# Final RMS norm and output path reworked: per-token sums, PE transposes, token-major stores

A Trainium2 kernel in raw Bass, reviewed for correctness before it was run.

## The reference

~~~python
import math
import jax, jax.numpy as jnp
from jax import lax
import numpy as np
D_MODEL = 2048
BATCH = 1
SEQ = 256
DEPTH = 1
N_META = 16
D_FF = 5632
EPS = 1e-6
HG_HEADS = 12
HG_DK = 128
HG_DV = 128
HG_K = HG_HEADS * HG_DK
HG_WIDTH = HG_HEADS * HG_DV
HG_CHUNK = 64
S5_GROUP = 16
S5_GROUPS = 32
S5_WIDTH = S5_GROUP * S5_GROUPS
S5_STATE = 64
DT_MIN = 1e-3
DT_MAX = 1e-1
IN_COLS = 3 * HG_K + HG_WIDTH + S5_WIDTH + 2 * D_MODEL
kernel_name = "hybrid_hgrn2_s5_macaron_meta"
def _rms_norm(x, g):
    xf = x.astype(jnp.float32)
    y = xf * lax.rsqrt(jnp.mean(xf * xf, axis=-1, keepdims=True) + EPS)
    return (y * g.astype(jnp.float32)).astype(x.dtype)
def _swiglu(x, w_gate, w_up, w_down):
    return (jax.nn.silu(x @ w_gate) * (x @ w_up)) @ w_down
def _split_points():
    sizes = (HG_K, HG_K, HG_WIDTH, HG_WIDTH, S5_WIDTH, D_MODEL)
    return [int(v) for v in np.cumsum(sizes)]
def _hgrn2_chunkwise(q, logf, k, v):
    B, L, H, DK = q.shape
    DV = v.shape[-1]
    n = L // HG_CHUNK
    def to_chunks(a):
        return a.reshape(B, n, HG_CHUNK, H, a.shape[-1]).swapaxes(0, 1)
    causal = jnp.tril(jnp.ones((HG_CHUNK, HG_CHUNK), bool))[None, :, :, None, None]
    def step(S, inp):
        qi, gi, ki, vi = inp
        b = jnp.cumsum(gi, axis=1)
        b_last = b[:, -1]
        o_inter = jnp.einsum('bthk,bhkv->bthv', qi * jnp.exp(b), S)
        diff = b[:, :, None] - b[:, None, :]
        decay = jnp.exp(jnp.where(causal, diff, -jnp.inf))
        attn = jnp.einsum('bthk,bshk,btshk->btsh', qi, ki, decay)
        o_intra = jnp.einsum('btsh,bshv->bthv', attn, vi)
        k_dec = ki * jnp.exp(b_last[:, None] - b)
        S_new = jnp.exp(b_last)[..., None] * S + jnp.einsum('bchk,bchv->bhkv', k_dec, vi)
        return S_new, o_inter + o_intra
    S0 = jnp.zeros((B, H, DK, DV), jnp.float32)
    _, o = lax.scan(step, S0, tuple(map(to_chunks, (q, logf, k, v))))
    return o.swapaxes(0, 1).reshape(B, L, H, DV)
def _s5_scan(u, lam_re, lam_im, log_step, b_re, b_im, c_re, c_im, d_skip):
    f32 = jnp.float32
    lr, li = lam_re.astype(f32), lam_im.astype(f32)
    dt = jnp.exp(log_step.astype(f32))[:, None]
    mag = jnp.exp(lr * dt)
    abar_re, abar_im = mag * jnp.cos(li * dt), mag * jnp.sin(li * dt)
    num_re, num_im = abar_re - 1.0, abar_im
    den = lr * lr + li * li
    coef_re = (num_re * lr + num_im * li) / den
    coef_im = (num_im * lr - num_re * li) / den
    br, bi = b_re.astype(f32), b_im.astype(f32)
    bbar_re = coef_re[..., None] * br - coef_im[..., None] * bi
    bbar_im = coef_re[..., None] * bi + coef_im[..., None] * br
    bu_re = jnp.einsum('blgp,gnp->blgn', u, bbar_re)
    bu_im = jnp.einsum('blgp,gnp->blgn', u, bbar_im)
    a_re = jnp.broadcast_to(abar_re, bu_re.shape)
    a_im = jnp.broadcast_to(abar_im, bu_im.shape)
    def combine(e1, e2):
        ar1, ai1, br1, bi1 = e1
        ar2, ai2, br2, bi2 = e2
        return (ar2 * ar1 - ai2 * ai1,
                ar2 * ai1 + ai2 * ar1,
                ar2 * br1 - ai2 * bi1 + br2,
                ar2 * bi1 + ai2 * br1 + bi2)
    _, _, xr, xi = lax.associative_scan(combine, (a_re, a_im, bu_re, bu_im), axis=1)
    y = (jnp.einsum('gpn,blgn->blgp', c_re.astype(f32), xr)
         - jnp.einsum('gpn,blgn->blgp', c_im.astype(f32), xi))
    return y + d_skip.astype(f32) * u
def _mixer(u, lb, w_in, hg_norm, hg_w_proj, s5_lam_re, s5_lam_im, s5_log_step,
           s5_b_re, s5_b_im, s5_c_re, s5_c_im, s5_d, s5_w_glu_a, s5_w_glu_b, w_out):
    f32 = jnp.float32
    B, L, _ = u.shape
    proj = u @ w_in
    q, f_logit, i_in, g_out, s5_u, gate_hg, gate_s5 = jnp.split(proj, _split_points(), axis=-1)
    qh = (jax.nn.silu(q.astype(f32)) * HG_DK ** -0.5).reshape(B, L, HG_HEADS, HG_DK)
    f = lb + (1.0 - lb) * jax.nn.sigmoid(f_logit.astype(f32))
    logf = jnp.log(f).reshape(B, L, HG_HEADS, HG_DK)
    kh = (1.0 - f).reshape(B, L, HG_HEADS, HG_DK)
    vh = i_in.astype(f32).reshape(B, L, HG_HEADS, HG_DV)
    pad = HG_CHUNK - N_META
    padw = ((0, 0), (pad, 0), (0, 0), (0, 0))
    o = _hgrn2_chunkwise(jnp.pad(qh, padw), jnp.pad(logf, padw),
                         jnp.pad(kh, padw), jnp.pad(vh, padw))[:, pad:]
    o = o * lax.rsqrt(jnp.mean(o * o, axis=-1, keepdims=True) + EPS)
    o = o.reshape(B, L, HG_WIDTH) * hg_norm.astype(f32) * jax.nn.silu(g_out.astype(f32))
    y_hg = o.astype(u.dtype) @ hg_w_proj
    us = s5_u.astype(f32).reshape(B, L, S5_GROUPS, S5_GROUP)
    ys = _s5_scan(us, s5_lam_re, s5_lam_im, s5_log_step, s5_b_re, s5_b_im,
                  s5_c_re, s5_c_im, s5_d)
    z = jax.nn.gelu(ys.reshape(B, L, S5_WIDTH)).astype(u.dtype)
    y_s5 = (z @ s5_w_glu_a) * jax.nn.sigmoid(z @ s5_w_glu_b)
    merged = jax.nn.sigmoid(gate_hg) * y_hg + jax.nn.sigmoid(gate_s5) * y_s5
    return merged @ w_out
def setup_inputs(seed: int = 0) -> dict:
    key = jax.random.key(seed)
    ks = jax.random.split(key, 32)
    f32 = jnp.float32
    def nrm(k, shape, scale):
        return jax.random.normal(k, shape, f32) * scale
    def gain(k, shape):
        return 1.0 + 0.02 * jax.random.normal(k, shape, f32)
    Ld = DEPTH
    n_idx = jnp.arange(S5_STATE, dtype=f32)
    return {
        "x": nrm(ks[0], (BATCH, SEQ, D_MODEL), 1.0),
        "meta_tokens": nrm(ks[1], (N_META, D_MODEL), 1.0),
        "norm_ffn1": gain(ks[2], (Ld, D_MODEL)),
        "ffn1_w_gate": nrm(ks[3], (Ld, D_MODEL, D_FF), D_MODEL ** -0.5),
        "ffn1_w_up": nrm(ks[4], (Ld, D_MODEL, D_FF), D_MODEL ** -0.5),
        "ffn1_w_down": nrm(ks[5], (Ld, D_FF, D_MODEL), D_FF ** -0.5),
        "norm_mix": gain(ks[6], (Ld, D_MODEL)),
        "w_in": nrm(ks[7], (Ld, D_MODEL, IN_COLS), D_MODEL ** -0.5),
        "hg_lower_bounds": nrm(ks[8], (Ld + 1, HG_K), 0.1),
        "hg_norm": gain(ks[9], (Ld, HG_WIDTH)),
        "hg_w_proj": nrm(ks[10], (Ld, HG_WIDTH, D_MODEL), HG_WIDTH ** -0.5),
        "s5_lam_re": -0.5 + nrm(ks[11], (Ld, S5_GROUPS, S5_STATE), 0.01),
        "s5_lam_im": math.pi * n_idx + nrm(ks[12], (Ld, S5_GROUPS, S5_STATE), 0.01),
        "s5_log_step": jax.random.uniform(ks[13], (Ld, S5_GROUPS), f32,
                                          math.log(DT_MIN), math.log(DT_MAX)),
        "s5_b_re": nrm(ks[14], (Ld, S5_GROUPS, S5_STATE, S5_GROUP), (2 * S5_GROUP) ** -0.5),
        "s5_b_im": nrm(ks[15], (Ld, S5_GROUPS, S5_STATE, S5_GROUP), (2 * S5_GROUP) ** -0.5),
        "s5_c_re": nrm(ks[16], (Ld, S5_GROUPS, S5_GROUP, S5_STATE), (2 * S5_STATE) ** -0.5),
        "s5_c_im": nrm(ks[17], (Ld, S5_GROUPS, S5_GROUP, S5_STATE), (2 * S5_STATE) ** -0.5),
        "s5_d": nrm(ks[18], (Ld, S5_GROUPS, S5_GROUP), 1.0),
        "s5_w_glu_a": nrm(ks[19], (Ld, S5_WIDTH, D_MODEL), S5_WIDTH ** -0.5),
        "s5_w_glu_b": nrm(ks[20], (Ld, S5_WIDTH, D_MODEL), S5_WIDTH ** -0.5),
        "w_out": nrm(ks[21], (Ld, D_MODEL, D_MODEL), D_MODEL ** -0.5),
        "norm_ffn2": gain(ks[22], (Ld, D_MODEL)),
        "ffn2_w_gate": nrm(ks[23], (Ld, D_MODEL, D_FF), D_MODEL ** -0.5),
        "ffn2_w_up": nrm(ks[24], (Ld, D_MODEL, D_FF), D_MODEL ** -0.5),
        "ffn2_w_down": nrm(ks[25], (Ld, D_FF, D_MODEL), D_FF ** -0.5),
        "norm_final": gain(ks[26], (D_MODEL,)),
    }
def reference(x, meta_tokens, norm_ffn1, ffn1_w_gate, ffn1_w_up, ffn1_w_down, norm_mix,
              w_in, hg_lower_bounds, hg_norm, hg_w_proj, s5_lam_re, s5_lam_im, s5_log_step,
              s5_b_re, s5_b_im, s5_c_re, s5_c_im, s5_d, s5_w_glu_a, s5_w_glu_b, w_out,
              norm_ffn2, ffn2_w_gate, ffn2_w_up, ffn2_w_down, norm_final):
    B = x.shape[0]
    meta = jnp.broadcast_to(meta_tokens.astype(x.dtype)[None], (B, N_META, D_MODEL))
    h = jnp.concatenate([meta, x], axis=1)
    lbs = jnp.cumsum(jax.nn.softmax(hg_lower_bounds.astype(jnp.float32), axis=0), axis=0)
    for l in range(DEPTH):
        h = h + 0.5 * _swiglu(_rms_norm(h, norm_ffn1[l]), ffn1_w_gate[l], ffn1_w_up[l], ffn1_w_down[l])
        mix = _mixer(_rms_norm(h, norm_mix[l]), lbs[l], w_in[l], hg_norm[l], hg_w_proj[l],
                     s5_lam_re[l], s5_lam_im[l], s5_log_step[l], s5_b_re[l], s5_b_im[l],
                     s5_c_re[l], s5_c_im[l], s5_d[l], s5_w_glu_a[l], s5_w_glu_b[l], w_out[l])
        h = h + mix.astype(h.dtype)
        h = h + 0.5 * _swiglu(_rms_norm(h, norm_ffn2[l]), ffn2_w_gate[l], ffn2_w_up[l], ffn2_w_down[l])
    return _rms_norm(h, norm_final)[:, N_META:]
_drawn_inputs = setup_inputs
def setup_inputs(seed=0):
    import zlib
    import numpy as np
    out = dict(_drawn_inputs(seed))
    spreads = {}
    factors = {'meta_tokens': 2.78,
     'norm_ffn1': 6.141,
     'norm_mix': 5.666,
     'hg_lower_bounds': 8.0,
     'hg_norm': 21.989,
     's5_lam_re': 64.0,
     's5_lam_im': 40.184,
     's5_log_step': 41.8,
     's5_b_re': 56.968,
     's5_b_im': 56.792,
     's5_c_re': 56.224,
     's5_c_im': 55.656,
     'norm_ffn2': 23.826,
     'norm_final': 8.408}
    for name, (base, spread) in spreads.items():
        noise = np.random.default_rng([zlib.crc32(name.encode()), seed]).standard_normal(out[name].shape)
        drawn = base * np.exp(spread * noise) if base else spread * noise
        out[name] = __import__('jax').numpy.asarray(drawn.astype(out[name].dtype))
    for name, factor in factors.items():
        out[name] = (out[name] * factor).astype(out[name].dtype)
    return out
~~~

## The kernel before

This version passed the check below.

Parts that the change does not touch are left out, as marked.

~~~python
import concourse.bass as bass
from concourse import mybir
from contextlib import ExitStack
P = 128
D = 2048
DT = D // P
META, SEQ = 16, 256
T = META + SEQ
FF = 5632
HEADS, DK = 12, 128
HG = HEADS * DK
GROUPS, GP, STATE = 32, 16, 64
S5W = GROUPS * GP
UT = S5W // P
ST = GROUPS * STATE // P
SPU = ST // UT
EPS = 1e-6
LEVELS = 8
SLOTS = 6
KT, NC = 4, 256
RING = 4
LEAD = 3
FF_BLOCKS = FF // NC
HALVES = (12, 10)
HT = HALVES[0] * 2
HG_BLOCKS = HG // NC
U_BLOCK = 4 * HG_BLOCKS
GATE_BLOCK = U_BLOCK + S5W // NC
GATES = 2 * D // NC
GA = 6
GB = GATES - GA
PAIRED = HEADS - 1
FFN_QUADS = 2 * FF_BLOCKS + 2 * (FF // (KT * P))
Q_U = FFN_QUADS
Q_SCAN = Q_U + S5W // NC
Q_REST = Q_SCAN + ST
Q_HEADS = Q_REST + 3 * HG_BLOCKS - ST
Q_GLU = Q_HEADS + HG_BLOCKS + GATES
Q_PROJ = Q_GLU + 4 * (S5W // (KT * P))
Q_OUT = Q_PROJ + 2 * (HG // (KT * P))
Q_FFN2 = Q_OUT + 2 * (D // (KT * P))
UNITS = 4 * (Q_FFN2 + FFN_QUADS)
STORES = ((0, 1), (1, 2)) + tuple((k, k + 2) for k in range(2, DT, 2))
PASS_GLU, PASS_PROJ, PASS_OUT, PASS_FFN2 = 4, 8, 10, 12
PASSES_BEFORE = (0, PASS_GLU, PASS_FFN2, 16)
NORM_BANK = (7, 7, 7, 0)
M_HEADS = 20
M_GLU = M_HEADS + HG_BLOCKS + GATES
GLU_BANK = (0, 4, 0, 4) + 3 * (2, 6, 0, 4)
GLU_FREE = {v: 4 * PASS_GLU + (v - 2 if v < 4 else v - 4) + 1 for v in (2, 3, *range(6, 16))}
PROJ_FREE = tuple(4 * PASS_GLU + 12 + GLU_BANK[12:].index(2 * j) + 1 for j in range(4))
PI = 3.14159265358979
TWO_PI_PARTS = (6.28125, 0.0019340515136718750, 1.2556659146e-06)
INV_TWO_PI = 0.15915494309189535
ROUNDER = 12582912.0
GELU_A, GELU_B = 0.044715, 1.5957691216057308
class Tally:
    def __init__(self, engine, sem):
        self.engine, self.sem, self.base, self.n = engine, sem, 0, 0
    def __call__(self, ins):
        ins.then_inc(self.sem, 1)
        self.n += 1
    def join(self):
# ... lines 64 to 70 left out
def program(nc, hT, gains, ffn1, w_in, hg_lb, hg_norm, w_proj, s5v, s5b, s5c, s5d, w_glu, w_out, ffn2, outT):
    f32, f32r, i32 = mybir.dt.float32, mybir.dt.float32r, mybir.dt.int32
    bf16 = mybir.dt.bfloat16
    ALU, ACT, AX = mybir.AluOpType, mybir.ActivationFunctionType, mybir.AxisListType
    MUL, ADD, SUB = ALU.mult, ALU.add, ALU.subtract
    ds = bass.ds
    top = ExitStack()
    with top:
        def sem(name):
            return top.enter_context(nc.semaphore(name))
        def sb(name, shape, dt=f32):
            return top.enter_context(nc.sbuf_tensor(name, shape, dt))
# ... lines 83 to 99 left out
        ps = top.enter_context(nc.psum_tensor("ps", [P, 8, 512], f32))
        def at(offset, name, shape, dt=f32):
            with ExitStack() as c:
                if offset:
                    c.enter_context(nc.sbuf_tensor("below_" + name, [P, offset], f32))
                return c.enter_context(nc.sbuf_tensor(name, shape, dt))
        TAB = 2 * HT * T + 2016
# ... lines 107 to 117 left out
        QFV = 3 * HEADS * T
# ... lines 119 to 132 left out
        HD = QFV + 5120 + 3072
# ... lines 134 to 139 left out
        dia = at(HD + 5920, "dia", [P, 2, 32])
        sgs = at(HD + 6048, "sgs", [P, 2, SEQ])
        zg = at(U5, "zg", [P, UT, SEQ])
        att = at(HD + 6560, "att", [P, 3, P])
        att_m = at(HD + 6944, "att_m", [P, 2, P])
        v_tok = at(HD + 7200, "v_tok", [P, 2, P])
        v_meta = at(HD + 7456, "v_meta", [P, P])
        inv_seq = at(HD + 7584, "inv_seq", [P, SEQ])
        assert HD + 7584 + SEQ <= TAB + 2 * ST * T + 2048
        o_hi = at(0, "o_hi", [P, HEADS, T], f32r)
        o_lo = at(QFV + 5120, "o_lo", [P, HEADS, SEQ], f32r)
        gates_b = qfv[:, HEADS:3 * HEADS, 0:SEQ].rearrange("p (s b) t -> p s b t", s=2)
        y_a = at(HD, "y_a", [P, 8, SEQ])
        y_b = at(HD + 2048, "y_b", [P, 8, SEQ])
        ybuf = (y_a, y_b)
        raw_ready = [sem(f"raw_ready{j}") for j in range(RING)]
        hi_ready = sem("hi_ready")
        lo_ready = sem("lo_ready")
        unit_done = sem("unit_done")
        x_in = [sem(f"x_in{c}") for c in range(4)]
        x_first = [sem(f"x_first{c}") for c in range(2)]
        w_first = [sem(f"w_first{c}") for c in range(2)]
        first_hi = sem("first_hi")
        first_lo = sem("first_lo")
        ones_ready = sem("ones_ready")
        small_in = [sem(f"small_in{c}") for c in range(9)]
        consts = sem("consts")
        dve_step = sem("dve_step")
        pool_step = sem("pool_step")
        act_step = sem("act_step")
        sq_ready = sem("sq_ready")
# ... lines 171 to 218 left out
        ss_ready = sem("ss_ready")
        rr_ready = sem("rr_ready")
        on_ready = sem("on_ready")
        ot_psum = sem("ot_psum")
        ot_done = sem("ot_done")
        sgo_ready = sem("sgo_ready")
        gates_ready = sem("gates_ready")
        og_ready = sem("og_ready")
        ohi_ready = sem("ohi_ready")
        o_ready = sem("o_ready")
        glu_sig = sem("glu_sig")
        merged = sem("merged")
        mhi_ready = sem("mhi_ready")
        m_ready = sem("m_ready")
        gained = sem("gained")
        y_final = sem("y_final")
        tile_done = sem("tile_done")
        tile_out = sem("tile_out")
        tile_sq = sem("tile_sq")
        folded = sem("folded")
        stored = [sem(f"stored{c}") for c in range(4)]
        block = top.enter_context(nc.Block())
        @block.sync
        def _(sp):
            def load(j, w, group, col, u):
                if not isinstance(u, int) or u >= RING:
                    sp.wait_ge(lo_ready, u + 1)
                packed, across = w
                sp.dma_start(raw[:, j:j + 1, :, :].rearrange("p a t n -> p a (t n)"),
                             packed[ds(group * across + col, 1), :, :].rearrange("u p x -> p u x")).then_inc(raw_ready[j], 16)
            def column_block(w, col, q, before=None):
# ... lines 250 to 253 left out
            def passes(w, first_group, groups, q):
# ... lines 255 to 259 left out
                return q
            def load_x(k0, k1, landed):
                sp.dma_start(h[:, k0:k1, :], hT[:, k0:k1, :]).then_inc(landed, 16)
            def load_first(w_gate, w_up):
                for c, (k0, k1) in enumerate(((0, 1), (1, 2), (2, 4))):
# ... lines 265 to 272 left out
            def load_small(j):
                if j == 0:
                    sp.dma_start(sv[:, 0:3, :], s5v).then_inc(small_in[1], 16)
                    sp.dma_start(lb[:, :, :], hg_lb).then_inc(small_in[2], 16)
                elif j == 1:
                    sp.dma_start(hgn[:, :], hg_norm).then_inc(small_in[3], 16)
                    sp.dma_start(dsk[:, :], s5d).then_inc(small_in[4], 16)
                elif j == 2:
                    sp.dma_start(btmp[:, 0:2 * ST * GP].rearrange("p (r j c) -> p r j c", r=2, j=ST), s5b)\
                        .then_inc(small_in[5], 16)
                else:
                    sp.wait_ge(consts, 2)
                    for g in range(2):
                        sp.dma_start(cd[64 * g:64 * g + 64, :, :, g * GP:(g + 1) * GP], s5c[64 * g:64 * g + 64])\
# ... lines 287 to 304 left out
            ffn(*ffn1, 0)
            columns(U_BLOCK, 2, Q_U)
            with sp.Fori(0, UT) as ut:
                column_block(w_in, ut, ut * SPU + Q_SCAN)
                for jj in range(1, SPU):
                    column_block(w_in, ut * 3 + HG_BLOCKS + jj - 1, ut * SPU + Q_SCAN + jj)
            columns(UT, HG_BLOCKS - UT, Q_REST)
            columns(3 * HG_BLOCKS, HG_BLOCKS, Q_HEADS)
            columns(GATE_BLOCK, GATES, Q_HEADS + HG_BLOCKS)
            for v in range(16):
                load(v % 4, w_glu[v % 2], 0, v // 2, 4 * Q_GLU + v)
            passes(w_proj, 0, HG // (KT * P), Q_PROJ)
            passes(w_out, 0, D // (KT * P), Q_OUT)
            ffn(*ffn2, Q_FFN2)
            out = outT
            for c, (k0, k1) in enumerate(STORES):
                sp.wait_ge(y_final, c + 1)
                sp.dma_start(out[:, k0:k1, :], h[:, k0:k1, META:T]).then_inc(stored[c % 4], 16)
            for c in range(4):
                sp.wait_ge(stored[c], 16 * len(STORES[c::4]))
        @block.tensor
        def _(pe):
            pe.sem_inc(unit_done, RING)
            pe.sem_inc(bu_done, 1)
            pe.sem_inc(cx_done, 1)
            def unit(j, u, banks, n, rhs, start, stop, need=None, wide=False, by_tile=False):
                first = isinstance(u, int) and u < RING
                if not first:
                    pe.wait_ge(lo_ready, u + RING + 1)
                by_column = [(c, k) for c in range(2) for k in range(KT)]
                by_row = [(c, k) for k in range(KT) for c in range(2)]
                for c, k in by_column if need is None else by_row:
                    if need is not None and c == 0:
                        pe.wait_ge(x_ready, need + k + 1)
                    if first and c == 0 and u == 0 and k < KT - 1:
# ... lines 340 to 362 left out
            def rows(parts, first, c0, n):
                return lambda k: halves_of(parts[:, first + k, :, c0:c0 + n])
            def column_block(q, banks, c0, x_need, between=None, fresh=False, wide=False):
                for j in range(4):
                    by_tile = fresh
# ... lines 368 to 371 left out
                    if between:
                        between(j)
            def one_pass(index, q, groups, parts, c0, n, need, free=None, wide=False, final=False):
                def quad(g, start, stop):
                    need(g)
                    for j in range(4):
                        if start and free:
                            free(j)
                        if start and index:
                            pe.wait_ge(pair_out, PROJ_FREE[j] if index == PASS_PROJ else 4 * (index - 1) + j + 1)
                        def rhs(k):
                            if parts is None:
                                kk = ds(g * 4 + k, 1)
                                return (o_hi[:, kk, 0:n].rearrange("p a t -> p (a t)"),
                                        o_lo[:, kk, :].rearrange("p a t -> p (a t)"), None)
                            if isinstance(g, int):
                                return halves_of(parts[:, 4 * g + k, :, c0:c0 + n])
                            return halves_of(parts[:, ds(g * 4 + k, 1), :, c0:c0 + n].rearrange("p a s t -> p (a s) t"))
                        unit(j, (g + q) * 4 + j, 2 * j, n, rhs, start, stop,
                             wide=wide and not (final and j == 3), by_tile=final and stop and j == 3)
                quad(0, True, groups == 1)
                if groups > 2:
                    with pe.Fori(1, groups - 1) as g:
                        quad(g, False, False)
                if groups > 1:
                    quad(groups - 1, False, True)
            def norm(index, c0):
                if index:
                    pe.wait_ge(pair_out, 4 * PASSES_BEFORE[index] + (0 if NORM_BANK[index] else -3))
                if index == 3:
                    total = ps[:, NORM_BANK[index], 0:T - c0]
                    pe.wait_ge(tile_sq, 1)
                    pe.matmul(total, ones[:, :], scr[:, 2, c0:T], start=True, stop=False)
                    pe.wait_ge(folded, 4)
                    pe.matmul(total, ones[:, :], scr[:, 4, c0:T], start=False, stop=False)
                    pe.wait_ge(sq_ready, 8 * index + 8)
                    pe.matmul(total, ones[:, :], scr[:, 3, c0:T], start=False, stop=True).then_inc(sq_used, 1)
                    return
                pe.wait_ge(folded, index + 1)
                pe.matmul(ps[:, NORM_BANK[index], 0:T - c0], ones[:, :], scr[:, 4, c0:T], start=True, stop=True)\
                    .then_inc(sq_used, 1)
            def ffn(f, c0, q):
                first, index = 0, f * PASS_FFN2
                for blocks in HALVES:
                    done = f * FF_BLOCKS + first
                    if index:
                        pe.wait_ge(pair_out, 4 * index - 2)
                    def first_blocks():
                        pe.wait_ge(gated, 1)
                        pe.wait_ge(hidden, 1)
                        for u in range(2 * RING):
                            g, s = u // 2, u % 2
                            unit(u % RING, u, 2 * s, T, rows(xs, 4 * g, 0, T), g == 0, g == 3, 4 * g)
                        column_block(2, 4, 0, 0, lambda j: norm(0, 0) if j == 0 else None)
                        pe.wait_ge(hidden, 2)
                        column_block(3, 2, 0, 0)
                    def block(b, mean=False):
                        pe.wait_ge(gated, b + done + 1)
                        column_block(b * 2 + q, 0, c0, f * 2 * DT, fresh=mean, wide=f == 1)
# ... lines 431 to 453 left out
            ffn(0, 0, 0)
            pe.wait_ge(pair_out, 4 * PASS_GLU - 2)
            column_block(Q_U, 0, 0, DT, lambda j: norm(1, 0) if j == 1 else None, fresh=True)
            pe.wait_ge(bbar_ready, 1)
# ... lines 458 to 529 left out
            def mix(hd):
# ... lines 531 to 535 left out
                pe.matmul(ps[:, 2, P:2 * P], att[:, 2, :], v_tok[:, 0, :], start=False, stop=False)
                pe.matmul(ps[:, 2, P:2 * P], att_m[:, 1, :], v_meta[:, :], start=False, stop=True).then_inc(o_done, 1)
            def back(hd):
                pe.wait_ge(on_ready, hd + 1)
# ... lines 540 to 548 left out
            def glu(v):
                if v in GLU_FREE:
                    pe.wait_ge(pair_out, GLU_FREE[v])
                unit(v % 4, 4 * Q_GLU + v, GLU_BANK[v], SEQ, rows(zs, 0, 0, SEQ), True, True)
            with pe.Fori(0, PAIRED) as hd:
# ... lines 554 to 559 left out
            pe.wait_ge(block_out, M_GLU)
            glu(1)
            mix(last)
            glu(2)
            glu(3)
            back(last)
            glu(4)
            pe.wait_ge(ot_done, HEADS + 1)
            for v in range(5, 16):
                glu(v)
            for p in range(2):
                one_pass(PASS_PROJ + p, Q_PROJ + 3 * p, 3, None, 0, SEQ, lambda g: pe.wait_ge(o_ready, HEADS))
            for p in range(2):
                one_pass(PASS_OUT + p, Q_OUT + 4 * p, 4, xs, META, SEQ, lambda g: pe.wait_ge(m_ready, g * 2 + 2))
            ffn(1, META, Q_FFN2)
            norm(3, META)
        @block.scalar
        def _(act):
            step = Tally(act, act_step)
            act.sem_inc(ot_done, 1)
            act.dma_start(gain[:, :, :], gains).then_inc(small_in[0], 16)
            def split(q, j):
                slot = (j + LEAD) % 4
                if isinstance(q, int) and 4 * q + j + LEAD >= UNITS:
                    return
                q1 = q + (j + LEAD) // 4
                act.wait_ge(raw_ready[slot], q1 * 16 + 16)
                act.wait_ge(unit_done, q * 4 + j + LEAD + 1)
                act.activation(w_hi[:, slot, :, :], raw[:, slot, :, :], ACT.Copy).then_inc(hi_ready, 1)
            def square(index, c0, k):
                if index:
                    act.wait_ge(pair_out, 4 * (PASSES_BEFORE[index] - 2) + k + 1)
                if k >= 3:
                    act.wait_ge(summed, 7 * index + k - 2)
                at_k = 2 * (k % 2) if k else 4
                act.activation(scr[:, at_k:at_k + 2, c0:T], h[:, 2 * k:2 * k + 2, c0:T], ACT.Square).then_inc(sq_ready, 1)
            def root(index, c0):
                act.wait_ge(sq_used, index + 1)
                act.activation(scr[:, 4, c0:T], ps[:, NORM_BANK[index], 0:T - c0], ACT.Sqrt, bias=small[:, 1:2])\
                    .then_inc(root_ready, 1)
            def load_sqrt():
                act.activation(spare[:, :], small[:, 0:1], ACT.Sqrt)
# ... lines 602 to 617 left out
            def last_square(c):
                if c:
                    act.wait_ge(pair_out, 4 * PASSES_BEFORE[3])
                else:
                    act.wait_ge(summed, 7 * 3 + 5)
                    act.wait_ge(tile_out, 1)
                ins = act.activation(scr[:, 2 + c, META:T], h[:, DT - 2 + c, META:T], ACT.Square)
                ins.then_inc(sq_ready if c else tile_sq, 1)
            def last_gain(k):
                act.wait_ge(sq_ready, 8 * 3 + k + 1)
                for t in (2 * k, 2 * k + 1):
                    ins = act.activation(h[:, t, META:T], h[:, t, META:T], ACT.Copy, scale=gain[:, 3, t:t + 1])
                ins.then_inc(gained, 1)
            def ffn(f, c0, q, between=None):
                first = 0
                for blocks in HALVES:
                    done = f * FF_BLOCKS + first
                    def block(b, mean=False, ahead=0):
                        start = mean and not f
                        if not start:
# ... lines 638 to 652 left out
                        act.wait_ge(hidden, b + done + 2)
                        act.activation(h_hi[:, ds(b * 2, 2), c0:T], scr[:, 2:4, c0:T], ACT.Copy).then_inc(hhi_ready, 1)
                    peeled = 0 if first else 1
                    if peeled:
# ... lines 657 to 664 left out
                    for p in range(2):
# ... lines 666 to 677 left out
                        def next_x(j):
                            if j == 0:
                                act.wait_ge(pair_out, 4 * (PASS_GLU - 1))
                            for k in (2 * j, 2 * j + 1):
                                upper(1, c0, k)
# ... lines 683 to 687 left out
            def head_inputs(hd):
                def tile(t):
                    return qfv[:, ds(hd + t, 1), :].rearrange("p a t -> p (a t)")
                act.activation(scr[:, 1, :], tile(HEADS), ACT.Sigmoid).then_inc(f_sig, 1)
                act.activation(scr[:, 0, 0:SEQ], tile(0)[:, META:T], ACT.Sigmoid)
                act.wait_ge(f_sig, hd + 1)
                act.activation(fm[:, 0:T], scr[:, 1, :], ACT.Identity, scale=lb[:, 1, ds(hd, 1)],
                               bias=lb[:, 0, ds(hd, 1)]).then_inc(f_made, 1)
                act.activation(scr[:, 2, :], tile(2 * HEADS), ACT.Copy).then_inc(v_staged, 1)
                act.wait_ge(f_made, hd + 1)
                act.activation(ks[:, 0, :], fm[:, 0:T], ACT.Identity, scale=-1.0, bias=small[:, 3:4]).then_inc(head_in, 1)
            def parameters(stage):
                if stage == 0:
# ... lines 701 to 713 left out
            for k in range(KT):
                act.wait_ge(x_first[k] if k < 2 else x_in[0], 16)
                upper(0, 0, k)
                act.wait_ge(w_first[k] if k < 2 else raw_ready[0], 16)
                act.activation(w_hi[:, 0, k, :], raw[:, 0, k, :], ACT.Copy).then_inc(first_hi if k < KT - 1 else hi_ready, 1)
            def first_split(u):
                act.wait_ge(raw_ready[u], 16)
# ... lines 721 to 751 left out
            for r in range(2):
                ins = act.activation(bt[:, :, r, :], ps[:, 4 + r, :].rearrange("p (u s) -> p u s", u=UT), ACT.Copy)
            ins.then_inc(bt_out, 1)
            for j in range(4):
                split(Q_U + 1, j)
            act.wait_ge(tables, 1)
            act.wait_ge(bt_out, 1)
            def z_sigmoid(t):
                act.activation(zg[:, t, :], zg[:, t, :], ACT.Sigmoid, scale=GELU_B).then_inc(z_sig, 1)
            def scan_group(ut, before):
                act.wait_ge(bu_done, ut * 2 + 1)
# ... lines 763 to 766 left out
                for jj in range(SPU):
                    for j in range(4):
                        split(ut * SPU + Q_SCAN + jj, j)
                    if jj == 0:
                        act.wait_ge(cx_done, ut + 1)
                        act.activation(st_c[:, :, :, :], cd[:, ds(ut * SPU, SPU), :, :], ACT.Copy).then_inc(staged_c, 1)
                    if jj == 2 and before is not None:
                        act.wait_ge(z_arg, before + 1)
# ... lines 775 to 787 left out
            for j in range(4):
                split(Q_U + 19, j)
                if j == 1:
                    act.wait_ge(inv_moved, 1)
                    act.wait_ge(z_val, UT)
                    act.activation(z_hi[:, :, :], ys[:, :, :], ACT.Copy).then_inc(zhi_ready, 1)
            act.wait_ge(mask_ready, 1)
            act.wait_ge(block_out, M_HEADS)
# ... lines 796 to 803 left out
            def square_o(hd):
                act.wait_ge(o_done, hd + 1)
                for b in range(2):
                    ins = act.activation(scr[:, 3, b * P:(b + 1) * P], ps[:, 2, b * P:(b + 1) * P], ACT.Square,
                                         accum_out=ss[:, 0, b:b + 1])
                ins.then_inc(ss_ready, 1)
            def norm_o(hd):
                act.wait_ge(rr_ready, hd + 1)
                for b in range(2):
                    ins = act.activation(scr[:, 4, b * P:(b + 1) * P], ps[:, 2, b * P:(b + 1) * P], ACT.Copy,
                                         scale=ss[:, 1, b:b + 1])
                ins.then_inc(on_ready, 1)
            def upper_o(hd):
                act.wait_ge(ot_done, hd + 2)
# ... lines 818 to 875 left out
            for p in range(2):
                def take_merged(j, p=p):
                    act.wait_ge(merged, 4 * p + j + 1)
                    act.activation(x_hi[:, 8 * p + 2 * j:8 * p + 2 * j + 2, META:T], ybuf[p][:, 2 * j:2 * j + 2, :],
                                   ACT.Copy).then_inc(mhi_ready, 1)
                plain_pass(Q_PROJ + 3 * p, 3, take_merged)
            def next_x(j):
                if j == 0:
                    act.wait_ge(pair_out, 4 * (PASS_OUT + 1))
                    act.wait_ge(unit_done, 4 * (Q_OUT + 6) + RING)
                for k in (2 * j, 2 * j + 1):
                    upper(2, META, k)
            for p in range(2):
                plain_pass(Q_OUT + 4 * p, 4, lambda j, p=p: square(2, META, 4 * p + j), next_x if p else None)
            act.wait_ge(unit_done, 4 * Q_FFN2 + RING)
            for k in range(DT // 2, DT):
                upper(2, META, k)
                if k == 3 * DT // 4 - 1:
                    split(Q_FFN2, 0)
            ffn(1, META, Q_FFN2)
            root(3, META)
            last_gain(6)
            last_gain(7)
        @block.vector
        def _(dve):
            step = Tally(dve, dve_step)
            tt, ts, stt = dve.tensor_tensor, dve.tensor_scalar, dve.scalar_tensor_tensor
            dve.sem_inc(lo_ready, RING)
            for credit in (gated, hidden, bu_taken, ys_done):
                dve.sem_inc(credit, 1)
            def split(q, j):
                slot = (j + LEAD) % 4
                if isinstance(q, int) and 4 * q + j + LEAD >= UNITS:
                    return
                dve.wait_ge(hi_ready, q * 4 + j + LEAD + 1)
                tt(w_lo[:, slot, :, :], raw[:, slot, :, :], w_hi[:, slot, :, :].bitcast(f32), SUB).then_inc(lo_ready, 1)
            def settle(q, j):
                dve.wait_ge(lo_ready, q * 4 + j + LEAD + 1 + RING)
            def root_inverse(index, c0):
                dve.wait_ge(root_ready, index + 1)
                out = inv[:, :] if index == 1 else scr[:, 5, c0:T]
                dve.reciprocal(out, scr[:, 4, c0:T]).then_inc(rms_inv, 1)
            def lower(index, c0, k):
                dve.wait_ge(xhi_ready, index * DT + k + 1)
                stt(x_lo[:, k, c0:T], h[:, k, c0:T], gain[:, index, k:k + 1], x_hi[:, k, c0:T].bitcast(f32), MUL, SUB)\
                    .then_inc(x_ready, 1)
            def add_squares(index, c0, k):
                dve.wait_ge(sq_ready, 8 * index + k + 1)
                if k > 1:
                    dve.wait_ge(summed, 7 * index + k - 1)
                at_k = 2 * (k % 2)
                tt(scr[:, 4:6, c0:T], scr[:, 4:6, c0:T], scr[:, at_k:at_k + 2, c0:T], ADD).then_inc(summed, 1)
            def fold(index, c0):
                dve.wait_ge(summed, 7 * index + (7 if index < 3 else 6))
                tt(scr[:, 4, c0:T], scr[:, 4, c0:T], scr[:, 5, c0:T], ADD).then_inc(folded, 1)
            def plain_pass(q, groups, take, before=None, beside=None):
                if groups > 1:
# ... lines 933 to 945 left out
            def ffn(f, c0, q, between=None):
# ... lines 947 to 949 left out
                for blocks in HALVES:
                    done = f * FF_BLOCKS + first
                    def block(b, mean=False, ahead=0):
                        start = mean and not f
                        at_gate = 4 if not f and not mean and ahead else 0
# ... lines 955 to 957 left out
                        if mean:
                            root_inverse(2 * f, c0)
                            dve.wait_ge(rms_inv, 2 * f + 1)
                        if start:
                            split(2, 0)
# ... lines 963 to 1001 left out
                    for p in range(2):
                        def residual_tile(c):
                            row = h[:, DT - 2 + c, c0:T]
                            if c == 0:
                                dve.wait_ge(tile_done, 1)
                            stt(row, ps[:, 6 + c, 0:T - c0], 0.5, row, MUL, ADD).then_inc(pair_out if c else tile_out, 1)
                        def residual(j, p=p):
                            if f and first and p and j == 3:
# ... lines 1010 to 1015 left out
                            stt(h[:, rows, c0:T], ps[:, 2 * j:2 * j + 2, 0:T - c0], 0.5, h[:, rows, c0:T], MUL, ADD)\
                                .then_inc(pair_out, 1)
                        if first:
                            dve.wait_ge(pair_out, 4 * (f * PASS_FFN2 + p + 1))
                        def add(j, p=p):
                            if f and p and j == 3:
# ... lines 1022 to 1035 left out
            def parameters(stage):
# ... lines 1037 to 1051 left out
                if stage == 2:
                    dve.wait_ge(sv_pool, 3)
                    dve.reciprocal(sv[:, 13, :], sv[:, 12, :]).then_inc(den_inv, 1)
            dve.wait_ge(small_in[0], 16)
            for k in range(KT):
# ... lines 1057 to 1194 left out
            def head_levels(hd, first, last):
# ... lines 1196 to 1203 left out
                if last == 7:
                    step.join()
                    ts(ks[:, 5, 0:META], ks[:, 4, 0:META], fm[:, f_at[7]:f_at[7] + 1], None, MUL).then_inc(levels, 1)
            split(Q_REST, 0)
            take_scan_block(UT - 1, SPU - 1)
# ... lines 1209 to 1240 left out
            def place(hd):
                step.join()
                dve.wait_ge(v_ready, hd + 1)
                for g in range(0, P, 32):
                    ins = dve.tensor_copy(att[g:g + 32, 0:2, g:g + 32], dia[g:g + 32, :, :])
                ins.then_inc(att_ready, 1)
            def gate_o(hd, gates_made):
                dve.wait_ge(og_ready, gates_made)
# ... lines 1249 to 1309 left out
            def glu_take(v):
                p, j = v // 8, v // 2 % 4
                yy, out = ybuf[p][:, 2 * j:2 * j + 2, :], ps[:, GLU_BANK[v]:GLU_BANK[v] + 2, 0:SEQ]
                if v % 2 == 0:
                    dve.wait_ge(unit_done, 4 * Q_GLU + RING + v + 1)
                    dve.tensor_copy(yy, out).then_inc(pair_out, 1)
                    return
                dve.wait_ge(glu_sig, v // 2 + 1)
                dve.wait_ge(pair_out, 4 * PASS_GLU + v)
                tt(yy, out, yy, MUL).then_inc(pair_out, 1)
                dve.wait_ge(pair_out, 4 * PASS_GLU + v + 1)
                step(tt(yy, yy, gates_b[:, :, (DT + 8 * p + 2 * j) // 2 - GA, :], MUL))
            last = HEADS - 1
# ... lines 1323 to 1340 left out
            for p in range(2):
                def take_proj(j, p=p):
                    t = 8 * p + 2 * j
                    gate = gates_a[:, t:t + 2, :] if t < 2 * GA else gates_b[:, :, t // 2 - GA, :]
                    yy = ybuf[p][:, 2 * j:2 * j + 2, :]
                    tt(scr[:, 0:2, 0:SEQ], ps[:, 2 * j:2 * j + 2, 0:SEQ], gate, MUL).then_inc(pair_out, 1)
                    dve.wait_ge(pair_out, 4 * (PASS_PROJ + p) + j + 1)
                    tt(yy, yy, scr[:, 0:2, 0:SEQ], ADD).then_inc(merged, 1)
                    dve.wait_ge(merged, 4 * p + j + 1)
# ... lines 1350 to 1352 left out
            for p in range(2):
                def take_out(j, p=p):
                    t = 8 * p + 2 * j
                    tt(h[:, t:t + 2, META:T], ps[:, 2 * j:2 * j + 2, 0:SEQ], h[:, t:t + 2, META:T], ADD).then_inc(pair_out, 1)
                def add(j, p=p):
                    if 4 * p + j >= 2:
                        add_squares(2, META, 4 * p + j - 1)
                def next_x(j):
                    for k in (2 * j, 2 * j + 1):
                        lower(2, META, k)
                plain_pass(Q_OUT + 4 * p, 4, take_out, add, next_x if p else None)
            add_squares(2, META, 7)
            fold(2, META)
            for k in range(DT // 2, DT):
                lower(2, META, k)
                if k == 3 * DT // 4 - 1:
                    split(Q_FFN2, 0)
            ffn(1, META, Q_FFN2)
            root_inverse(3, META)
            dve.wait_ge(rms_inv, 4)
            for k0, k1 in STORES:
                dve.wait_ge(gained, k0 // 2 + 1)
                y = h[:, k0:k1, META:T]
                tt(y, y, scr[:, 5:6, META:T].broadcast_to([P, k1 - k0, SEQ]), MUL).then_inc(y_final, 1)
        @block.gpsimd
        def _(pool):
            step = Tally(pool, pool_step)
            tt, ts = pool.tensor_tensor, pool.tensor_scalar
            def chain(ins):
                step(ins)
                step.join()
            pool.memset(ones[:, :], 1.0 / D).then_inc(ones_ready, 1)
            for c, value in enumerate((1.0 / DK, EPS, -0.5, 1.0)):
                pool.memset(small[:, c:c + 1], value)
            chain(pool.memset(ident[:, :], 0.0))
            pool.affine_select(out=ident[:, :], in_=ident[:, :], compare_op=ALU.not_equal, fill=1.0, base=0,
                               pattern=[[-1, P]], channel_multiplier=1).then_inc(consts, 1)
            pool.memset(cd[:, :, :, :], 0.0).then_inc(consts, 1)
            pool.memset(bd[:, :, :, :], 0.0)
# ... lines 1392 to 1402 left out
            chain(ts(v[8], v[5], 0.5, None, MUL))
            ts(v[9], v[5], 0.25, None, MUL).then_inc(sv_pool, 1)
            chain(tt(v[12], lr, lr, MUL))
            chain(tt(v[7], li, li, MUL))
# ... lines 1407 to 1503 left out
            with pool.Fori(0, HEADS) as hd:
# ... lines 1505 to 1507 left out
                chain(tt(ss[:, 1, :], ss[:, 1, :], small[:, 1:2].broadcast_to([P, 2]), ADD))
                tt(ss[:, 1, :], ss[:, 1, :], small[:, 2:3].broadcast_to([P, 2]), ALU.pow).then_inc(rr_ready, 1)
            step.done(HEADS)
def kernel(x, meta_tokens, norm_ffn1, ffn1_w_gate, ffn1_w_up, ffn1_w_down, norm_mix, w_in, hg_lower_bounds, hg_norm,
# ... lines 1512 to 1518 left out
    def tensor(name, a):
        a = np.ascontiguousarray(a)
        arrays[name] = a
        return nc.dram_tensor(name, a.shape, mybir.dt.from_np(a.dtype), kind="ExternalInput").ap()
# ... lines 1523 to 1532 left out
    args = [
        tensor("hT", rows(np.concatenate([np.asarray(meta_tokens), np.asarray(x)[0]]).T)),
        tensor("gains", np.stack([tiles(g, DT) for g in (norm_ffn1, norm_mix, norm_ffn2, norm_final)], 1)),
        [units(n, np.asarray(w)[0]) for n, w in (("gate1", ffn1_w_gate), ("up1", ffn1_w_up), ("down1", ffn1_w_down))],
        units("w_in", np.asarray(w_in)[0]),
        tensor("hg_lb", np.stack([tiles(r, HEADS) for r in np.asarray(hg_lower_bounds)], 1)),
        tensor("hg_norm", tiles(hg_norm, HEADS)),
        units("w_proj", np.asarray(hg_w_proj)[0]),
        tensor("s5v", np.stack([tiles(v, ST) for v in (s5_lam_re, s5_lam_im, np.repeat(np.asarray(s5_log_step)[0], STATE))], 1)),
        tensor("s5b", np.stack([np.asarray(b).reshape(ST, P, GP).transpose(1, 0, 2) for b in (s5_b_re, s5_b_im)], 1)),
        tensor("s5c", np.stack([np.asarray(c)[0].transpose(0, 2, 1).reshape(ST, P, GP).transpose(1, 0, 2)
                                for c in (s5_c_re, s5_c_im)], 2)),
        tensor("s5d", tiles(s5_d, UT)),
        [units(n, np.asarray(w)[0]) for n, w in (("glu_a", s5_w_glu_a), ("glu_b", s5_w_glu_b))],
        units("w_out", np.asarray(w_out)[0]),
        [units(n, np.asarray(w)[0]) for n, w in (("gate2", ffn2_w_gate), ("up2", ffn2_w_up), ("down2", ffn2_w_down))],
        nc.dram_tensor("outT", (P, DT, SEQ), mybir.dt.float32, kind="ExternalOutput").ap(),
    ]
    program(nc, *args)
    r = run_bass_kernel_spmd(nc, [arrays], core_ids=[0])
    return r.results[0]["outT"].transpose(2, 1, 0).reshape(SEQ, D)[None]
~~~

## The change

The tail of the kernel should emit the output token-major, so that each store writes 2 KiB row pieces and the host no longer transposes. The PE forms the mean square per token as a column by using the squared tiles as the stationary operand. It then transposes the gained tiles into PSUM, and VectorE and ScalarE each evacuate one half of the tokens with a per-partition 1/rms scale. The root and reciprocal shrink to two values per partition, and the gain for the last four tiles moves to VectorE so that it overlaps the norm.

~~~diff
--- before.py
+++ after.py
@@ -39,12 +39,11 @@
 Q_PROJ = Q_GLU + 4 * (S5W // (KT * P))
 Q_OUT = Q_PROJ + 2 * (HG // (KT * P))
 Q_FFN2 = Q_OUT + 2 * (D // (KT * P))
 UNITS = 4 * (Q_FFN2 + FFN_QUADS)
-STORES = ((0, 1), (1, 2)) + tuple((k, k + 2) for k in range(2, DT, 2))
 PASS_GLU, PASS_PROJ, PASS_OUT, PASS_FFN2 = 4, 8, 10, 12
 PASSES_BEFORE = (0, PASS_GLU, PASS_FFN2, 16)
-NORM_BANK = (7, 7, 7, 0)
+NORM_BANK = (7, 7, 7)
 M_HEADS = 20
 M_GLU = M_HEADS + HG_BLOCKS + GATES
 GLU_BANK = (0, 4, 0, 4) + 3 * (2, 6, 0, 4)
 GLU_FREE = {v: 4 * PASS_GLU + (v - 2 if v < 4 else v - 4) + 1 for v in (2, 3, *range(6, 16))}
@@ -151,8 +150,10 @@
         gates_b = qfv[:, HEADS:3 * HEADS, 0:SEQ].rearrange("p (s b) t -> p s b t", s=2)
         y_a = at(HD, "y_a", [P, 8, SEQ])
         y_b = at(HD + 2048, "y_b", [P, 8, SEQ])
         ybuf = (y_a, y_b)
+        y_tok = at(HD, "y_tok", [P, 2, D])
+        last_four = at(HD + 2 * D, "last_four", [P, 4, SEQ])
         raw_ready = [sem(f"raw_ready{j}") for j in range(RING)]
         hi_ready = sem("hi_ready")
         lo_ready = sem("lo_ready")
         unit_done = sem("unit_done")
@@ -230,9 +231,12 @@
         merged = sem("merged")
         mhi_ready = sem("mhi_ready")
         m_ready = sem("m_ready")
         gained = sem("gained")
-        y_final = sem("y_final")
+        last_gained = sem("last_gained")
+        turned = sem("turned")
+        y_left = sem("y_left")
+        y_right = sem("y_right")
         tile_done = sem("tile_done")
         tile_out = sem("tile_out")
         tile_sq = sem("tile_sq")
         folded = sem("folded")
@@ -316,13 +320,14 @@
             passes(w_proj, 0, HG // (KT * P), Q_PROJ)
             passes(w_out, 0, D // (KT * P), Q_OUT)
             ffn(*ffn2, Q_FFN2)
             out = outT
-            for c, (k0, k1) in enumerate(STORES):
-                sp.wait_ge(y_final, c + 1)
-                sp.dma_start(out[:, k0:k1, :], h[:, k0:k1, META:T]).then_inc(stored[c % 4], 16)
+            for c in range(8):
+                b, columns_of = c % 2, slice(512 * (c // 2), 512 * (c // 2) + 512)
+                sp.wait_ge((y_left, y_right)[b], c // 2 + 1)
+                sp.dma_start(out[b * P:(b + 1) * P, columns_of], y_tok[:, b, columns_of]).then_inc(stored[c % 4], 16)
             for c in range(4):
-                sp.wait_ge(stored[c], 16 * len(STORES[c::4]))
+                sp.wait_ge(stored[c], 32)
         @block.tensor
         def _(pe):
             pe.sem_inc(unit_done, RING)
             pe.sem_inc(bu_done, 1)
@@ -396,21 +401,38 @@
                 if groups > 1:
                     quad(groups - 1, False, True)
             def norm(index, c0):
                 if index:
-                    pe.wait_ge(pair_out, 4 * PASSES_BEFORE[index] + (0 if NORM_BANK[index] else -3))
-                if index == 3:
-                    total = ps[:, NORM_BANK[index], 0:T - c0]
-                    pe.wait_ge(tile_sq, 1)
-                    pe.matmul(total, ones[:, :], scr[:, 2, c0:T], start=True, stop=False)
-                    pe.wait_ge(folded, 4)
-                    pe.matmul(total, ones[:, :], scr[:, 4, c0:T], start=False, stop=False)
-                    pe.wait_ge(sq_ready, 8 * index + 8)
-                    pe.matmul(total, ones[:, :], scr[:, 3, c0:T], start=False, stop=True).then_inc(sq_used, 1)
-                    return
+                    pe.wait_ge(pair_out, 4 * PASSES_BEFORE[index])
                 pe.wait_ge(folded, index + 1)
                 pe.matmul(ps[:, NORM_BANK[index], 0:T - c0], ones[:, :], scr[:, 4, c0:T], start=True, stop=True)\
                     .then_inc(sq_used, 1)
+            def last_norm():
+                def sums(k, start, stop):
+                    for b in range(2):
+                        ins = pe.matmul(ps[:, 4 * b + 3, 511:512], scr[:, k, META + b * P:META + (b + 1) * P], ones[:, 0:1],
+                                        start=start, stop=stop)
+                    return ins
+                pe.wait_ge(pair_out, 4 * PASSES_BEFORE[3] - 2)
+                pe.wait_ge(tile_sq, 1)
+                sums(2, True, False)
+                pe.wait_ge(folded, 4)
+                sums(4, False, False)
+                pe.wait_ge(sq_ready, 8 * 3 + 8)
+                sums(3, False, True).then_inc(sq_used, 1)
+                for q4 in range(4):
+                    if q4 < 3:
+                        pe.wait_ge(gained, 2 * q4 + 2)
+                    else:
+                        pe.wait_ge(last_gained, 4)
+                    if q4 == 3:
+                        pe.wait_ge(root_ready, 4)
+                    for b in range(2):
+                        for i in range(4):
+                            tile = h[:, 4 * q4 + i, META + b * P:META + (b + 1) * P] if q4 < 3 \
+                                else last_four[:, i, b * P:(b + 1) * P]
+                            ins = pe.transpose(ps[:, 4 * b + q4, i * P:(i + 1) * P], tile, ident[:, :])
+                        ins.then_inc(turned, 1)
             def ffn(f, c0, q):
                 first, index = 0, f * PASS_FFN2
                 for blocks in HALVES:
                     done = f * FF_BLOCKS + first
@@ -571,9 +593,9 @@
                 one_pass(PASS_PROJ + p, Q_PROJ + 3 * p, 3, None, 0, SEQ, lambda g: pe.wait_ge(o_ready, HEADS))
             for p in range(2):
                 one_pass(PASS_OUT + p, Q_OUT + 4 * p, 4, xs, META, SEQ, lambda g: pe.wait_ge(m_ready, g * 2 + 2))
             ffn(1, META, Q_FFN2)
-            norm(3, META)
+            last_norm()
         @block.scalar
         def _(act):
             step = Tally(act, act_step)
             act.sem_inc(ot_done, 1)
@@ -892,11 +914,15 @@
                 upper(2, META, k)
                 if k == 3 * DT // 4 - 1:
                     split(Q_FFN2, 0)
             ffn(1, META, Q_FFN2)
-            root(3, META)
-            last_gain(6)
-            last_gain(7)
+            act.wait_ge(sq_used, 4)
+            act.activation(ss[:, 0, :], ps[:, 3:8:4, 511], ACT.Sqrt, bias=small[:, 1:2]).then_inc(root_ready, 1)
+            act.wait_ge(rms_inv, 4)
+            for q4 in range(4):
+                act.wait_ge(turned, 2 * q4 + 2)
+                act.activation(y_tok[:, 1, 512 * q4:512 * q4 + 512], ps[:, 4 + q4, :], ACT.Copy, scale=ss[:, 1, 1:2])\
+                    .then_inc(y_right, 1)
         @block.vector
         def _(dve):
             step = Tally(dve, dve_step)
             tt, ts, stt = dve.tensor_tensor, dve.tensor_scalar, dve.scalar_tensor_tensor
@@ -1367,14 +1393,21 @@
                 lower(2, META, k)
                 if k == 3 * DT // 4 - 1:
                     split(Q_FFN2, 0)
             ffn(1, META, Q_FFN2)
-            root_inverse(3, META)
+            for k in range(4):
+                if k == 2:
+                    dve.wait_ge(tile_out, 1)
+                else:
+                    dve.wait_ge(pair_out, 64 if k == 3 else 63)
+                ts(last_four[:, k, :], h[:, DT - 4 + k, META:T], gain[:, 3, DT - 4 + k:DT - 3 + k], None, MUL)\
+                    .then_inc(last_gained, 1)
+            dve.wait_ge(root_ready, 4)
+            dve.reciprocal(ss[:, 1, :], ss[:, 0, :]).then_inc(rms_inv, 1)
             dve.wait_ge(rms_inv, 4)
-            for k0, k1 in STORES:
-                dve.wait_ge(gained, k0 // 2 + 1)
-                y = h[:, k0:k1, META:T]
-                tt(y, y, scr[:, 5:6, META:T].broadcast_to([P, k1 - k0, SEQ]), MUL).then_inc(y_final, 1)
+            for q4 in range(4):
+                dve.wait_ge(turned, 2 * q4 + 1)
+                ts(y_tok[:, 0, 512 * q4:512 * q4 + 512], ps[:, q4, :], ss[:, 1, 0:1], None, MUL).then_inc(y_left, 1)
         @block.gpsimd
         def _(pool):
             step = Tally(pool, pool_step)
             tt, ts = pool.tensor_tensor, pool.tensor_scalar
@@ -1545,9 +1578,9 @@
         tensor("s5d", tiles(s5_d, UT)),
         [units(n, np.asarray(w)[0]) for n, w in (("glu_a", s5_w_glu_a), ("glu_b", s5_w_glu_b))],
         units("w_out", np.asarray(w_out)[0]),
         [units(n, np.asarray(w)[0]) for n, w in (("gate2", ffn2_w_gate), ("up2", ffn2_w_up), ("down2", ffn2_w_down))],
-        nc.dram_tensor("outT", (P, DT, SEQ), mybir.dt.float32, kind="ExternalOutput").ap(),
+        nc.dram_tensor("outT", (SEQ, D), mybir.dt.float32, kind="ExternalOutput").ap(),
     ]
     program(nc, *args)
     r = run_bass_kernel_spmd(nc, [arrays], core_ids=[0])
-    return r.results[0]["outT"].transpose(2, 1, 0).reshape(SEQ, D)[None]
+    return r.results[0]["outT"][None]
~~~

## The check

The check is the build for the chip, then a run in the instruction-level simulator with its race detector on. The run must end, and the outputs must be finite and agree with the reference within bounds. The ways it can end:

A. it passes
B. a data race: two accesses to the same memory (SBUF, PSUM or DRAM) that nothing orders, a PSUM bank conflict among them
C. a semaphore race: a wait that different increments can meet, or an increment or clear that is not ordered with a wait and can change what the wait sees
D. deadlock or hang: instructions wait on each other for ever, whether the build finds the cycle, the simulator stops, or the run times out
E. NaN or inf turns up in an output or on the way
F. wrong values: finite, but they differ from the reference by more than the check allows
G. a read of memory that was never written or still holds another tile's data, or an access out of bounds
H. the build refuses the kernel: no space, an operand or instruction that the hardware rules do not allow, or a check of the builder such as low-precision accumulation
I. the chip stops the program with an error

## The review, before the run

**PSUM banks in `last_norm`, the riskiest part.** `sums` writes `ps[:, 4 * b + 3, 511:512]`, which is bank 3 for b=0 and bank 7 for b=1. The last FFN2 pass still has results in these banks. VectorE drains banks 2j and 2j+1 at `pair_out` 61+j, except that j=3 is split. `residual_tile(0)` reads bank 6 and raises `tile_out`. `residual_tile(1)` reads `ps[:, 7, 0:256]` and raises `pair_out` to 64.

The PE waits for `4 * PASSES_BEFORE[3] - 2` = 62, which frees banks 0 to 3, and then for `tile_sq` 1. `tile_sq` comes from `last_square(0)`, which needs only `summed` 26 and `tile_out` 1. Neither implies `pair_out` 64. So `sums(2, True, False)` with b=1 can write bank 7 while VectorE is reading it.

The columns differ (511 against 0:256), but bank and partitions are the same. The Trainium skill's PSUM page says a TensorE write and a VectorE read in one bank and quadrant collide even at disjoint columns. The timing invites it. Once the PE ends the bank-7 half of unit j=3, VectorE starts its 256-column read, and the next PE work is these one-column matmuls. `sums(4, ...)` waits only on `folded` 4 and may fall in the same window. Only `sums(3, ...)`, behind `sq_ready` 32, is ordered after `pair_out` 64. The old norm used bank 0 with a wait of 61, which covered its bank. The new wait covers bank 3 and not bank 7.

**Other bank use.** Transposes for q4=0..2 go to banks 0–2 and 4–6, after `sq_ready` 32 and therefore after every drain. q4=3 overwrites column 511 only after `root_ready` 4, when ScalarE has read it. VectorE reads banks 0–3 and ScalarE banks 4–7, each behind `turned`. Safe.

**Accumulation bits.** Each of banks 3 and 7 has one `start=True`, then two accumulating matmuls, and no other group opens there in between. The FFN2 groups are closed in PE order. Safe.

**Counts.**
- `sq_used`, `root_ready` and `rms_inv` each reach 4, from three earlier norms plus one.
- `gained` should reach 6 from `last_gain(0..5)`, whose calls are in left-out lines. The waits are 2, 4 and 6.
- `last_gained` is 4 and `turned` is 8, with VectorE at 2q+1 and ScalarE at 2q+2.
- `y_left` and `y_right` are 4 each. Each `stored` gets two DMAs, which gives 32.

**Deadlock.** VectorE fills `last_four` before it waits on `root_ready`. The PE runs the sums before the transposes. ScalarE does its root before it waits on `turned`. No cycle.

**Buffers.** `y_tok` spans HD..HD+4096 and `last_four` HD+4096..HD+5120, below the asserted end at HD+7840. HD is 17984, above the FFN hidden tiles that end near 13056. `ybuf` and the head buffers were consumed before FFN2 started. `ss` was last used in the heads.

**Same-engine reads.** `last_four` waits on `pair_out` 63, `tile_out` 1 and `pair_out` 64 for the tiles it reads. The reciprocal result is awaited through `rms_inv`.

**Layout.** Bank 4b+q4, column 128i+p holds feature 128(4q4+i)+p for token 128b+partition. This matches `y_tok[:, b, 512*q4...]` and output shape (SEQ, D). The scale `ss[:, 1, b]` comes from the same token column. `ones` is 1/D and EPS is the bias, as before.

**Build rules.** The transposes are fp32 into fp32 PSUM. `ps[:, 3:8:4, 511]` yields two elements, matching `ss[:, 0, :]`. The stepped slice is a small unknown.

The place that deserves the least trust is the b=1 matmul of `sums(2, True, False)` on bank 7. If only overlapping bytes counted, the version would pass. The partial wait on `pair_out` shows that bank ownership was meant to be respected.

Chances: A 29%, B 60%, C 1%, D 2%, E 1%, F 2%, G 1%, H 3%, I 1%.

Forecast: B

## The result

The version failed with a data race.

~~~text
PsumBankConflict: PSUM bank conflict (core 0): DVE READ(ps) and the earlier PE WRITE(ps) both use PSUM bank 7, partitions 0-31, and nothing orders them: the earlier instruction is PE instruction #17242 and engine DVE is only synchronized with PE instructions through #17240. Two engines may not access one 2048-byte PSUM bank within the same 32-partition quadrant at the same time, reads included and whether or not their bytes overlap (here partitions 0-127 on PE and 0-127 on DVE): the bank is one single-ported RAM per partition and the hardware does not arbitrate. On trn2 the NEFF runs to completion and NRT reports TRAINIUM_NC_ERROR_TYPE_PSUM_COLLISION (NRT_EXEC_COMPLETED_WITH_ERR, code 1004), a colliding read can return corrupted data and a colliding Activation or DVE write is mostly dropped; measured for every pairing of a PE write, an Activation read or write and a DVE read or write in one block, clean across quadrants and across banks. Order the two with a semaphore wait, or put them on different banks. (neuron-cc's scheduler fences such pairs, in a pass concourse does not run; Tile serializes the accesses to each PSUM bank.)
Prior Instruction I-9280 :  PE Matmult out=[dt.float32@ps_set+4095:[[4096, 128], [1, 1]]] in=[dt.float32@ones_set:[[128, 128], [1, 1]], dt.float32@scr_set+688:[[1632, 128], [1, 128]]] start_tensor_calc=True stop_tensor_calc=False tile_size=(128, 128) tile_position=(0, 0) 
Current Instruction I-14025 : DVE TensorScalarPtr wait:S[unit_done]>=772 out=[dt.float32@h_set+4096:[[4352, 128], [1, 256]]] in=[dt.float32@ps_set+3584:[[4096, 128], [1, 256]], 0.5, dt.float32@h_set+4096:[[4352, 128], [1, 256]]] op0=AluOpType.mult reverse0=False op1=AluOpType.add reverse1=False apply_transpose=False is_tensor_scalar_addr=False is_scalar_tensor_tensor=True is_tensor_tensor_scan=False negate_second_output=False  update:S[pair_out]++1
~~~

## The repair

A later version passed the same check. Against the failing version:

~~~diff
--- before.py
+++ after.py
@@ -403,34 +403,34 @@
             def norm(index, c0):
                 if index:
                     pe.wait_ge(pair_out, 4 * PASSES_BEFORE[index])
                 pe.wait_ge(folded, index + 1)
                 pe.matmul(ps[:, NORM_BANK[index], 0:T - c0], ones[:, :], scr[:, 4, c0:T], start=True, stop=True)\
                     .then_inc(sq_used, 1)
             def last_norm():
                 def sums(k, start, stop):
                     for b in range(2):
-                        ins = pe.matmul(ps[:, 4 * b + 3, 511:512], scr[:, k, META + b * P:META + (b + 1) * P], ones[:, 0:1],
+                        ins = pe.matmul(ps[:, 2 + b, 511:512], scr[:, k, META + b * P:META + (b + 1) * P], ones[:, 0:1],
                                         start=start, stop=stop)
                     return ins
                 pe.wait_ge(pair_out, 4 * PASSES_BEFORE[3] - 2)
                 pe.wait_ge(tile_sq, 1)
                 sums(2, True, False)
                 pe.wait_ge(folded, 4)
                 sums(4, False, False)
                 pe.wait_ge(sq_ready, 8 * 3 + 8)
                 sums(3, False, True).then_inc(sq_used, 1)
                 for q4 in range(4):
                     if q4 < 3:
                         pe.wait_ge(gained, 2 * q4 + 2)
                     else:
                         pe.wait_ge(last_gained, 4)
-                    if q4 == 3:
+                    if q4 == 2:
                         pe.wait_ge(root_ready, 4)
                     for b in range(2):
                         for i in range(4):
                             tile = h[:, 4 * q4 + i, META + b * P:META + (b + 1) * P] if q4 < 3 \
                                 else last_four[:, i, b * P:(b + 1) * P]
                             ins = pe.transpose(ps[:, 4 * b + q4, i * P:(i + 1) * P], tile, ident[:, :])
                         ins.then_inc(turned, 1)
             def ffn(f, c0, q):
                 first, index = 0, f * PASS_FFN2
@@ -910,19 +910,19 @@
             for p in range(2):
                 plain_pass(Q_OUT + 4 * p, 4, lambda j, p=p: square(2, META, 4 * p + j), next_x if p else None)
             act.wait_ge(unit_done, 4 * Q_FFN2 + RING)
             for k in range(DT // 2, DT):
                 upper(2, META, k)
                 if k == 3 * DT // 4 - 1:
                     split(Q_FFN2, 0)
             ffn(1, META, Q_FFN2)
             act.wait_ge(sq_used, 4)
-            act.activation(ss[:, 0, :], ps[:, 3:8:4, 511], ACT.Sqrt, bias=small[:, 1:2]).then_inc(root_ready, 1)
+            act.activation(ss[:, 0, :], ps[:, 2:4, 511], ACT.Sqrt, bias=small[:, 1:2]).then_inc(root_ready, 1)
             act.wait_ge(rms_inv, 4)
             for q4 in range(4):
                 act.wait_ge(turned, 2 * q4 + 2)
                 act.activation(y_tok[:, 1, 512 * q4:512 * q4 + 512], ps[:, 4 + q4, :], ACT.Copy, scale=ss[:, 1, 1:2])\
                     .then_inc(y_right, 1)
         @block.vector
         def _(dve):
             step = Tally(dve, dve_step)
             tt, ts, stt = dve.tensor_tensor, dve.tensor_scalar, dve.scalar_tensor_tensor
~~~

## Which parts matter

Each of these was run through the same check:

- only the part of the repair at lines 427 to 427 (from `if q4 == 3:`) of the failing version: failed with a data race, as before
- only the part of the repair at lines 919 to 919 (from `act.activation(ss[:, 0, :], ps[:, 3:8:4, 511], ACT.Sqrt, bias=small[:,`) of the failing version: failed with a data race, as before
- the repair without its part at lines 412 to 412 (from `ins = pe.matmul(ps[:, 4 * b + 3, 511:512], scr[:, k, META + b * P:META`) of the failing version: failed with a data race, as before
- the repair without its part at lines 427 to 427 (from `if q4 == 3:`) of the failing version: failed with a data race ("PsumBankConflict: PSUM bank conflict (core 0): Activation READ(ps) and the earlier PE WRITE(ps) both use PSUM bank 2, partitions 0-31, and nothing orders them: the earlier instruction is PE instruction #17265 and engine Activation is only synchronized with PE instructions through #17246. Two engines may not access one 2048-byte PSUM bank within the same 32-partition quadrant at the same time, reads included and whether or not their bytes overlap (here partitions 0-127 on PE and 0-127 on Activation): the bank is one single-ported RAM per partition and the")

## Why

**The fault.** `sums` writes `ps[:, 4 * b + 3, 511:512]`, which is bank 3 for b=0 and bank 7 for b=1. The wait before the first call is `pe.wait_ge(pair_out, 4 * PASSES_BEFORE[3] - 2)`, which is 62. The last FFN2 pass raises `pair_out` from 60 to 64: one step for each of the first three pairs of banks, and the last step with the read of bank 7. A value of 62 therefore says that banks 0 to 3 have been drained and says nothing of bank 7.

The second wait, `pe.wait_ge(tile_sq, 1)`, follows `last_square(0)`, which waits on `tile_out`. `tile_out` is raised by `residual_tile(0)`, the read of bank 6. Bank 7 is read by `residual_tile(1)`, which raises `pair_out` to 64, and no wait before `sums(2, True, False)` asks for 64.

**The two instructions in the message.**
- The PE output at `ps_set+4095` is 7·512 + 511, so it is bank 7, column 511.
- Its input at `scr_set+688` is 2·272 + 16 + 128. That is k=2 with b=1, and the flags are start True and stop False.
- The DVE input at `ps_set+3584` is 7·512, the first column of bank 7, with 256 columns.
- The DVE output at `h_set+4096` is 15·272 + 16, tile 15. The instruction updates `pair_out`, so it is `residual_tile(1)`.
- Its wait, `unit_done` ≥ 772, is `UNITS` (4·192 = 768) plus `RING` (4). That value marks the end of the last matmul unit.

From that point VectorE may read bank 7, and the PE may go on to the sums as soon as its waits for `pair_out` 62 and `tile_sq` 1 are met. The message says VectorE is synchronized with the PE only through #17240 and that the write is #17242. The columns do not overlap, but the rule applies to the bank and quadrant.

**The repair.**
- Line 412 is the cure. `ps[:, 2 + b, 511:512]` uses banks 2 and 3, and the existing wait for 62 already covers both. The order between drain and write becomes real, so the check is not merely silenced. The repair without line 412 failed as before.
- Line 919 makes ScalarE read `ps[:, 2:4, 511]`, where the sums now lie. Alone it left the race as it was. The repair without it was not run. By the code, the root would then take bank 7's column 511, which no longer holds a sum.
- Line 427 moves the `root_ready` wait from q4=3 to q4=2. The q4=2 transposes write bank 2, which now holds a sum until ScalarE has read it. Without this part the check reported an Activation read against a PE write in bank 2. Those transposes also cover column 511. Alone, line 427 changed nothing.

The repaired version passes with the rest of the rework unchanged: the transposes, `last_four`, the `y_tok` layout, the stores, the output shape and the two evacuations. None of these is part of the fault.

**Not settled.** Waiting for `pair_out` 64 before the first sums would also order bank 7, at the cost of a later start. That was not run. Whether `sums(4, False, False)` on bank 7 was also unordered depends on left-out lines, because it waits only on `folded`. `sums(3, False, True)` was ordered, since `last_square(1)` waits for 64.

## On a chip

It can do harm on a chip. The Trainium skill's PSUM page says that a TensorE write and a VectorE read in one bank and quadrant, even at disjoint columns, raise `PSUM_COLLISION` (status 1004) and that colliding reads can return wrong data, which here would go into residual tile 15. Whether the two would overlap in time on a given run is not shown.

## The review in hindsight

The review named the fault and the letter. The deciding step was to take each bank that `sums` touches and ask which semaphore value frees it: "The new wait covers bank 3 and not bank 7."

It did not stop at the second wait. It traced `tile_sq` back through `last_square(0)` to `tile_out`, found that this covers the bank 6 read, and concluded "Neither implies `pair_out` 64." It also did not accept disjoint columns as safe but applied the rule per bank and quadrant. The tool's message names the pair it predicted: the b=1 matmul of `sums(2, True, False)` against `residual_tile(1)`.

Its finding that column 511 is overwritten "only after `root_ready` 4" was right for banks 3 and 7. It is also the condition that the repair had to restore at q4=2 once the sums moved to banks 2 and 3. One sentence went further than the printed code: that "Only `sums(3, ...)`" is ordered after `pair_out` 64 rests, as far as `sums(4, ...)` is concerned, on left-out lines.

## What to carry to other kernels

When a result moves to another PSUM bank, or spreads from one bank to two, work out for each bank which semaphore value its last reader raises, and compare that with the wait in front of the write. Disjoint columns in one bank do not make a PE write and an engine's read safe; the bank and quadrant are the unit. Then check the next writer of the new bank as well: here moving the sums also required an earlier `root_ready` wait, and the run without it met a second conflict.
